# A change to a kernel

A Trainium2 kernel in raw Bass. Each change is traced through the code before it is run; then its result is given, and at the end why.

## The inputs

From the reference program:

~~~python
D_MODEL = 1024
BATCH = 1
SEQ = 512
DEPTH = 2
EPS = 1e-6
D_FF = 2816
RET_HEADS = 4
RET_DK = 128
RET_DV = 256
RET_QK = RET_HEADS * RET_DK
RET_V = RET_HEADS * RET_DV
RET_CHUNK = 128
ROPE_BASE = 10000.0
DIL_CONFIGS = ((128, 1), (512, 4), (2048, 16))
DIL_HEADS_PER_GROUP = 4
DIL_HEADS = DIL_HEADS_PER_GROUP * len(DIL_CONFIGS)
DIL_DH = 128
DIL_WIDTH = DIL_HEADS * DIL_DH
DIL_OUT = DIL_HEADS_PER_GROUP * DIL_DH
N_BUCKETS = 32
MAX_DISTANCE = 1024
NEG = -1e30
IN_SIZES = (RET_QK, RET_QK, RET_V, RET_V, DIL_WIDTH, DIL_WIDTH, DIL_WIDTH, D_MODEL, D_MODEL)
IN_WIDTH = sum(IN_SIZES)
IN_SPLITS = tuple(int(s) for s in np.cumsum(IN_SIZES)[:-1])
kernel_name = "hybrid_retention_dilated_macaron_encoder"
_drawn_inputs = setup_inputs
def setup_inputs(seed: int = 0) -> dict:
    key = jax.random.key(seed)
    ks = jax.random.split(key, 24)
    f32 = jnp.float32
    nrm = lambda k, shape, fan_in: jax.random.normal(k, shape, f32) * (fan_in ** -0.5)
    gain = lambda k, shape: 1.0 + 0.02 * jax.random.normal(k, shape, f32)
    decay_exp = (5.0 + jnp.arange(RET_HEADS, dtype=f32))[None, None, :] + \
        0.25 * jax.random.uniform(ks[9], (DEPTH, 2, RET_HEADS), f32)
    return {
        "x": jax.random.normal(ks[0], (BATCH, SEQ, D_MODEL), f32),
        "rel_bias": 0.2 * jax.random.normal(ks[1], (N_BUCKETS, DIL_HEADS), f32),
        "norm_ffn1": gain(ks[2], (DEPTH, D_MODEL)),
        "ffn1_gate": nrm(ks[3], (DEPTH, D_MODEL, D_FF), D_MODEL),
        "ffn1_up": nrm(ks[4], (DEPTH, D_MODEL, D_FF), D_MODEL),
        "ffn1_down": nrm(ks[5], (DEPTH, D_FF, D_MODEL), D_FF),
        "norm_mix": gain(ks[6], (DEPTH, D_MODEL)),
        "w_in": nrm(ks[7], (DEPTH, D_MODEL, IN_WIDTH), D_MODEL),
        "b_gate": 0.02 * jax.random.normal(ks[8], (DEPTH, 2 * D_MODEL), f32),
        "ret_decay_exp": decay_exp,
        "ret_norm": gain(ks[10], (DEPTH, RET_V)),
        "w_ret_o": nrm(ks[11], (DEPTH, RET_V, D_MODEL), RET_V),
        "dil_q_norm": gain(ks[12], (DEPTH, DIL_DH)),
        "dil_k_norm": gain(ks[13], (DEPTH, DIL_DH)),
        "w_dil_o": nrm(ks[14], (DEPTH, DIL_OUT, D_MODEL), DIL_OUT),
        "w_out": nrm(ks[15], (DEPTH, D_MODEL, D_MODEL), D_MODEL),
        "norm_ffn2": gain(ks[16], (DEPTH, D_MODEL)),
        "ffn2_gate": nrm(ks[17], (DEPTH, D_MODEL, D_FF), D_MODEL),
        "ffn2_up": nrm(ks[18], (DEPTH, D_MODEL, D_FF), D_MODEL),
        "ffn2_down": nrm(ks[19], (DEPTH, D_FF, D_MODEL), D_FF),
    }
def setup_inputs(seed=0):
    import zlib
    import numpy as np
    out = dict(_drawn_inputs(seed))
    spreads = {}
    factors = {'rel_bias': 3.463,
     'norm_ffn1': 3.932,
     'norm_mix': 2.862,
     'b_gate': 8.0,
     'ret_norm': 6.281,
     'dil_q_norm': 8.0,
     'dil_k_norm': 8.0,
     'norm_ffn2': 5.128}
    for name, (base, spread) in spreads.items():
        noise = np.random.default_rng([zlib.crc32(name.encode()), seed]).standard_normal(out[name].shape)
        drawn = base * np.exp(spread * noise) if base else spread * noise
        out[name] = __import__('jax').numpy.asarray(drawn.astype(out[name].dtype))
    for name, factor in factors.items():
        out[name] = (out[name] * factor).astype(out[name].dtype)
    return out
~~~

## The kernel

This version passes the check below. Parts that the changes do not touch are left out, as marked.

~~~python
import math
from typing import NamedTuple
import numpy as np
import concourse.bass as bass
from concourse import mybir
from contextlib import ExitStack
P = 128
SEQ, D_MODEL, DEPTH, D_FF = 512, 1024, 2, 2816
RET_HEADS, RET_DK, RET_DV = 4, 128, 256
DIL_GROUPS, DIL_HPG, DIL_DH = 3, 4, 128
N_BUCKETS, MAX_DISTANCE, EPS, NEG = 32, 1024, 1e-6, -1e30
KT = D_MODEL // P
NB = SEQ // P
# ... lines 14 to 16 left out
GROUPS = D_FF // GRP
PAIRS = (GROUPS - 1) // 2
NC, NT, WD = 2 * NB - 1, 2 * NB + 1, 2 * P
R_N = (0, 8, 16)
R_BG, R_RN, R_QN, R_KN, ROWS = 24, 40, 48, 49, 50
# ... lines 22 to 29 left out
MERGE_TILES = [2, 1, 1, 1, 1, 2, 8] + [2, 2, 8] * (KT - 2) + [8]
TILES = FFN_TILES + HEAD_TILES * RET_HEADS + MERGE_TILES + FFN_TILES
FFN_BASE = (0, len(FFN_TILES) + len(HEAD_TILES) * RET_HEADS + len(MERGE_TILES))
# ... lines 33 to 42 left out
def build(nc, x, rel_bias, norm_ffn1, ffn1_gate, ffn1_up, ffn1_down, norm_mix, w_in, b_gate, ret_decay_exp,
          ret_norm, w_ret_o, dil_q_norm, dil_k_norm, w_dil_o, w_out, norm_ffn2, ffn2_gate, ffn2_up, ffn2_down,
          c_ident, c_cos, c_sin, c_onehot, c_dist, c_sel, out):
# ... lines 46 to 48 left out
    x_spill = nc.dram_tensor("x_spill", [P, KT, SEQ], fp32, kind="Internal").ap()
    bias_diag = nc.dram_tensor("bias_diag", [DIL_GROUPS * DIL_HPG, NT * WD], fp32, kind="Internal")
    bias_full = nc.dram_tensor("bias_full", [P, DIL_HPG, NT, P], fp32, kind="Internal").ap()
    decay_diag = nc.dram_tensor("decay_diag", [DEPTH * RET_HEADS * NC, WD], fp32, kind="Internal")
    decay_full = nc.dram_tensor("decay_full", [P, DEPTH * RET_HEADS, NC, P], fp32, kind="Internal").ap()
# ... lines 54 to 59 left out
    with ctx:
        def sb(name, shape, dt=fp32):
            return ctx.enter_context(nc.sbuf_tensor(name, shape, dt))
        def sem(name):
            return ctx.enter_context(nc.semaphore(name))
# ... lines 65 to 67 left out
        xs = sb("xs", [P, KT, SEQ])
        h_hi = sb("h_hi", [P, KT, SEQ], f32r)
        h_lo = sb("h_lo", [P, KT, SEQ], f32r)
# ... lines 71 to 75 left out
        cos_r = sb("cos_r", [P, SEQ])
        sin_r = sb("sin_r", [P, SEQ])
        cos_t = sb("cos_t", [P, SEQ])
        sin_t = sb("sin_t", [P, SEQ])
        bias_sb = sb("bias_sb", [P, 1, NT, P])
# ... lines 81 to 83 left out
        ident = sb("ident", [P, P])
        ones = sb("ones", [P, 2])
        eps_c = sb("eps_c", [P, 1])
        params = sb("params", [P, DEPTH * ROWS])
        par = sb("par", [P, ROWS])
        gq = sb("gq", [P, 1])
        work = sb("work", [P, 17, SEQ])
        flat = work[:, :, :].rearrange("p t n -> p (t n)")
        def tiny(name, n=NB):
# ... lines 93 to 95 left out
        NQ = 2 * DIL_GROUPS * NB
# ... lines 97 to 99 left out
        relb = sb("relb", [N_BUCKETS + 1, 12])
        sel = sb("sel", [8, 56])
        dexp = sb("dexp", [8, 2])
        d_e, d_y, d_w, d_ln, d_d, d_s, d_s2, d_p, d_lg, d_m = (
            sb(f"d_{k}", [56, 2]) for k in ("e", "y", "w", "ln", "d", "s", "s2", "p", "lg", "m"))
        PB = [ctx.enter_context(nc.psum_tensor(f"proj{i}", [P, SEQ], fp32)) for i in range(4)]
        AB = [ctx.enter_context(nc.psum_tensor(f"acc{i}", [P, SEQ], fp32)) for i in range(4)]
        gate_s, sig, gated, hidden = (work[:, 2 * i:2 * i + 2, :] for i in range(4))
        n_sq, ssq = [work[:, 10, :], work[:, 11, :]], work[:, 12, :]
        ret_v = work[:, 0:2, :].rearrange("p t (b n) -> p (t b) n", n=RET_DV)
        silu = work[:, 2:4, :]
        dil_v = work[:, 4:7, :].rearrange("p g (b n) -> p g b n", n=P)
        s_sb = flat[:, 7 * SEQ:7 * SEQ + 768]
        p_t = flat[:, 7 * SEQ + 768:10 * SEQ]
        ret_pt = [work[:, 7, :], work[:, 8, :]]
        swap, rope_c = work[:, 10, :], work[:, 11, :]
        qk_sq = [work[:, 12, :], work[:, 13, :]]
        ret_og = [work[:, 10, :], work[:, 11, :]]
        ret_sq = [work[:, 9, :], work[:, 14, :]]
        v2_t = work[:, 15, :]
        mg_gate, mg_sigm = [work[:, 0:2, :], work[:, 10:12, :]], [work[:, 2:4, :], work[:, 12:14, :]]
# ... lines 121 to 131 stand in the diff
        dstep, d_exp, d_log, decay_done = sem("dstep"), sem("d_exp"), sem("d_log"), sem("decay_done")
        bias_out, decay_out, bias_exp, decay_exp = (sem(k) for k in ("bias_out", "decay_out", "bias_exp", "decay_exp"))
        raw_landed = [sem("raw_landed0"), sem("raw_landed1")]
        weights_hi, weights_lo, tiles_done = sem("weights_hi"), sem("weights_lo"), sem("tiles_done")
        par_ready, h_hi_ready, h_lo_ready = sem("par_ready"), sem("h_hi_ready"), sem("h_lo_ready")
        x_squared, ssq_added, norm_sum, norm_var = (sem(k) for k in ("x_squared", "ssq_added", "norm_sum", "norm_var"))
        norm_ln, norm_exp, norm_newton, norm_bcast = (sem(k) for k in ("norm_ln", "norm_exp", "norm_newton", "norm_bcast"))
        r_ready, rope_tables, r6_ready = sem("r_ready"), sem("rope_tables"), sem("r6_ready")
        gate_scaled, sig_ready, gated_ready, up_scaled = (sem(k) for k in ("gate_scaled", "sig_ready", "gated_ready", "up_scaled"))
        hidden_ready, hid_hi, hid_lo, ffn_x = (sem(k) for k in ("hidden_ready", "hid_hi", "hid_lo", "ffn_x"))
        x_spilled, x_restored = sem("x_spilled"), sem("x_restored")
        decay_landed, bias_landed = sem("decay_landed"), sem("bias_landed")
        swapped, rope_step, ret_v_ready, rg_scaled = (sem(k) for k in ("swapped", "rope_step", "ret_v_ready", "rg_scaled"))
        rg_sig, silu_ready, ret_s, ret_p, ret_pv = (sem(k) for k in ("rg_sig", "silu_ready", "ret_s", "ret_p", "ret_pv"))
        ret_o_read, ret_sum, ret_var, ret_ln, ret_exp, ret_newton, ret_bcast = (
            sem(k) for k in ("ret_o_read", "ret_sum", "ret_var", "ret_ln", "ret_exp", "ret_newton", "ret_bcast"))
        ret_y, ret_hi, ret_lo = sem("ret_y"), sem("ret_hi"), sem("ret_lo")
        qk_squared, qk_sum, qk_var, qk_ln, qk_exp, qk_newton = (
            sem(k) for k in ("qk_squared", "qk_sum", "qk_var", "qk_ln", "qk_exp", "qk_newton"))
        k_bcast, k_scaled, v01_ready, v2_scaled, v2_turned, v2_ready = (
            sem(k) for k in ("k_bcast", "k_scaled", "v01_ready", "v2_scaled", "v2_turned", "v2_ready"))
        dil_s, dil_biased, dil_max, dil_exp, dil_recip, dil_p = (
            sem(k) for k in ("dil_s", "dil_biased", "dil_max", "dil_exp", "dil_recip", "dil_p"))
        dil_t, dil_t_act, dil_t_dve, dil_pv, dil_hi, dil_lo = (
            sem(k) for k in ("dil_t", "dil_t_act", "dil_t_dve", "dil_pv", "dil_hi", "dil_lo"))
        mg_scaled, mg_sig, mg_y, mg_sum, mg_hi_ready, mg_lo_ready, mix_x = (
# ... lines 158 to 164 stand in the diff
                sp.wait_ge(weights_lo, u.index + 1)
                for dst, src in parts:
                    sp.dma_start(dst, src).then_inc(raw_landed[u.slot], 16)
            def slot(u, n=2048):
                return raw[:, u.slot:u.slot + 1, 0:n]
            def cols256(u, w, layer, col):
                v = slot(u).rearrange("p o (k c) -> p o k c", c=2 * P)
                load(u, [(v[:, :, k:k + 4, :], w[:, ds(layer, 1), k:k + 4, ds(col, 2 * P)]) for k in (0, 4)])
            def two_cols128(u, w, layer, col0, col1):
                v = slot(u).rearrange("p o (k c) -> p o k c", c=2 * P)
                load(u, [(v[:, :, :, 0:P], w[:, ds(layer, 1), :, ds(col0, P)]),
                         (v[:, :, :, P:2 * P], w[:, ds(layer, 1), :, ds(col1, P)])])
            def cols128(u, w, layer, col, kt):
                v = slot(u, kt * P).rearrange("p o (k c) -> p o k c", c=P)
                load(u, [(v[:, :, k:k + kt // 2, :], w[:, ds(layer, 1), k:k + kt // 2, ds(col, P)]) for k in (0, kt // 2)])
            def down_rows(u, w, layer, g):
                v = slot(u).rearrange("p o (k c) -> p o k c", c=D_MODEL)
                load(u, [(v[:, :, t:t + 1, :], w[:, ds(layer, 1), ds(2 * g + t, 1), :]) for t in (0, 1)])
            def ffn(l, f):
# ... lines 184 to 186 left out
                with sp.Fori(0, PAIRS) as i:
# ... lines 188 to 193 left out
            def head_units(l, n):
                at = lambda k: unit(l, HEAD_BASE + k, n, 8, 19)
                two_cols128(at(0), win_v, l, C_RQ + n * P, C_RK + n * P)
                cols256(at(1), win_v, l, C_RV + n * RET_DV)
                sp.wait_ge(ret_p, 4 * (4 * l + n) + FREE)
                sp.dma_start(decay_sb[:, :, :, :], decay_full[:, ds(4 * l + n, 1), :, :]).then_inc(decay_landed, 16)
                cols256(at(2), win_v, l, C_RG + n * RET_DV)
                for g in range(DIL_GROUPS):
                    col = 4 * g * P + n * P
                    two_cols128(at(3 + g), win_v, l, C_DQ + col, C_DK + col)
                cols128(at(6), win_v, l, C_DV + 8 * P + n * P, KT)
                two_cols128(at(7), win_v, l, C_DV + n * P, C_DV + 4 * P + n * P)
                sp.wait_ge(dil_biased, 12 * (4 * l + n) + FREE)
                sp.dma_start(bias_sb[:, :, :, :], bias_full[:, ds(n, 1), :, :]).then_inc(bias_landed, 16)
            def merge_gates(u, l, m):
                two_cols128(u, win_v, l, C_GR + m * P, C_GD + m * P)
            def merge_outs(u, l, m):
                v = slot(u, 1536).rearrange("p o (k c) -> p o k c", c=P)
                load(u, [(v[:, :, 0:8, :], reto_v[:, ds(l, 1), :, ds(m * P, P)]),
                         (v[:, :, 8:12, :], dilo_v[:, ds(l, 1), :, ds(m * P, P)])])
# ... lines 214 to 219 stand in the diff
                sp.wait_ge(bias_exp, 16 * 2 * DIL_HPG)
                with sp.Fori(0, RET_HEADS) as n:
                    head_units(l, n)
                merge_gates(unit(l, MERGE_BASE), l, 0)
                cols128(unit(l, MERGE_BASE + 1), reto_v, l, 0, KT)
                cols128(unit(l, MERGE_BASE + 2), win_v, l, C_GR + P, KT)
                cols128(unit(l, MERGE_BASE + 3), win_v, l, C_GD + P, KT)
                cols128(unit(l, MERGE_BASE + 4), dilo_v, l, 0, DIL_HPG)
                merge_outs(unit(l, MERGE_BASE + 5), l, 1)
                sp.wait_ge(x_spilled, 16 * (l + 1))
                sp.wait_ge(dil_s, 16 * (l + 1))
                sp.dma_start(xs[:, :, :], x_spill).then_inc(x_restored, 16)
                merge_wout(unit(l, MERGE_BASE + 6), l, 0)
                with sp.Fori(0, 3) as i:
                    for j in (0, 1):
                        at = lambda k: unit(l, MERGE_BASE + 7 + 3 * j + k, i, 6, 24)
                        merge_gates(at(0), l, 2 * i + j + 2)
                        merge_outs(at(1), l, 2 * i + j + 2)
                        merge_wout(at(2), l, 2 * i + j + 1)
                merge_wout(unit(l, MERGE_BASE + 25), l, 7)
                ffn(l, 1)
            sp.wait_ge(out_copied, 8)
            sp.dma_start(out.rearrange("(i r) d -> i r d", r=NB), x_tok).then_inc(stored, 16)
# ... lines 243 to 272 stand in the diff
        def _(pe):
            def three(o, s_hi, s_lo, m_hi, m_lo, start, stop):
                pe.matmul(o, s_hi, m_hi, start=start, stop=False)
                pe.matmul(o, s_hi, m_lo, start=False, stop=False)
                return pe.matmul(o, s_lo, m_hi, start=False, stop=stop)
            def begin(u):
                pe.wait_ge(weights_lo, u.index + 1 + LO_CREDIT)
            def tile_cols(u, bank, t, fresh=None, width=2 * P, between={}):
                for k in range(KT):
                    for step in between.get(k, ()):
                        step()
                    if fresh is not None:
                        pe.wait_ge(h_lo_ready, 8 * fresh + k + 1 + FREE)
                    c = k * width + t * P
                    last = three(bank[:, :], w_hi[:, u.slot, c:c + P], w_lo[:, u.slot, c:c + P],
                                 h_hi[:, k, :], h_lo[:, k, :], k == 0, k == KT - 1)
                last.then_inc(tiles_done, 1)
            def tile_tokens(u, bank, b):
                for k in range(KT):
                    c, t = k * 2 * P, slice(b * P, (b + 1) * P)
                    last = three(bank[:, 0:2 * P], h_hi[:, k, t], h_lo[:, k, t],
                                 w_hi[:, u.slot, c:c + 2 * P], w_lo[:, u.slot, c:c + 2 * P], k == 0, k == KT - 1)
                last.then_inc(tiles_done, 1)
            def norm_sums(N):
                pe.wait_ge(ssq_added, (KT - 1) * (N + 1))
                for b in range(NB):
                    last = pe.matmul(AB[0][:, b:b + 1], ssq[:, b * P:(b + 1) * P], ones[:, 0:1], start=True, stop=True)
                last.then_inc(norm_sum, 1)
            def spread(bank, col):
                for b in range(NB):
                    last = pe.matmul(bank[:, b * P:(b + 1) * P], col(b).to_broadcast([P, P]), ident[:, :],
                                     start=True, stop=True)
                return last
            def norm_spread(N):
                pe.wait_ge(norm_newton, 3 * N + 3)
                spread(AB[1], lambda b: r_col[:, b:b + 1]).then_inc(norm_bcast, 1)
            def ffn(l, f):
                base, q0, N = FFN_BASE[f], (2 * l + f) * GROUPS, 3 * l + 2 * f
                def gate(u, q, first=False):
                    begin(u)
                    for t in (0, 1):
                        pe.wait_ge(gate_scaled, 2 * q + t + 1)
                        tile_cols(u, PB[t], t, N if first else None)
                        if first:
                            (norm_sums, norm_spread)[t](N)
# ... lines 318 to 320 left out
                def down(u, q, half):
                    begin(u)
                    for m in range(KT):
# ... lines 324 to 335 left out
                with pe.Fori(0, PAIRS) as i:
# ... lines 337 to 355 left out
            def dil_turn(H, b):
# ... lines 357 to 359 left out
                for c in range(4):
                    pe.transpose(AB[2][:, c * P:(c + 1) * P], s_sb[:, c * P:(c + 1) * P], ident[:, :])
                for c in (4, 5):
                    last = pe.transpose(AB[1][:, (c - 2) * P:(c - 1) * P], s_sb[:, c * P:(c + 1) * P], ident[:, :])
                last.then_inc(dil_t, 1)
            def dil_values(H, b):
# ... lines 366 to 372 left out
                for a in range(NB):
# ... lines 374 to 383 left out
            def ret_values(H, a):
# ... lines 385 to 388 left out
                for e in (0, 1):
                    last = pe.matmul(AB[2 + e][:, :], ret_v[:, a, e * P:(e + 1) * P], ret_pt[a % 2], start=a == 0,
                                     stop=a == NB - 1)
                last.then_inc(ret_pv, 1)
            def qk_sums(H, i):
# ... lines 394 to 396 left out
                for b in range(NB):
# ... lines 398 to 400 left out
            def k_spread(H, g, bank):
                spread(bank, lambda b: rqk[:, (2 * g + 1) * NB + b:(2 * g + 1) * NB + b + 1]).then_inc(k_bcast, 1)
            def heads(l, n, prev, first=None):
# ... lines 404 to 493 left out
                for b in range(NB):
# ... lines 495 to 501 left out
                for b in range(NB):
                    last = pe.transpose(AB[2][:, b * P:(b + 1) * P], v2_t[:, b * P:(b + 1) * P], ident[:, :])
# ... lines 504 to 514 left out
            def merge(l):
# ... lines 516 to 535 left out
                def wout(u, M, half):
                    begin(u)
                    pe.wait_ge(mg_lo_ready, M + 1)
                    for m in range(KT):
# ... lines 540 to 543 left out
                M0, H = KT * l, 4 * l + 3
# ... lines 545 to 560 left out
                u = unit(l, MERGE_BASE + 3)
                begin(u)
                gate(u, M0 + 1, 1, 0, P, between={6: [turn(3)]})
                dil_values(H, 3)
                u = unit(l, MERGE_BASE + 4)
                begin(u)
                pe.wait_ge(dil_lo, 4 * (l + 1) + FREE)
                branch(u, M0, 1, 8, 12, 8)
                branches(unit(l, MERGE_BASE + 5), M0 + 1)
                wout(unit(l, MERGE_BASE + 6), M0, 0)
                with pe.Fori(0, 3) as i:
                    for j in (0, 1):
                        at = lambda k: unit(l, MERGE_BASE + 7 + 3 * j + k, i, 6, 24)
                        M = M0 + 2 * i + j + 1
                        gates(at(0), M + 1)
                        branches(at(1), M + 1)
                        wout(at(2), M, 1 - j)
# ... lines 578 to 592 stand in the diff
                    pe.wait_ge(ffn_x, m - 3)
                for r in range(NB):
                    last = pe.transpose(PB[m % 4][:, r * P:(r + 1) * P], x_tok[:, r, m * P:(m + 1) * P], ident[:, :])
                last.then_inc(x_transposed, 1)
            pe.wait_ge(ones_set, 1)
            pe.wait_ge(ffn_x, 8)
            with pe.Fori(0, DEPTH) as l:
                ffn(l, 0)
                heads(l, 0, False, 3 * l + 1)
                with pe.Fori(1, RET_HEADS) as n:
                    heads(l, n, True)
                merge(l)
                ffn(l, 1)
            pe.wait_ge(ffn_x, 8 + 8 * GROUPS * 2 * DEPTH)
            for r in range(NB):
                for half in (0, 1):
                    n = 2 * r + half
                    if n >= 4:
                        pe.wait_ge(out_copied, n - 3)
                    for m in range(4):
                        last = pe.transpose(AB[n % 4][:, m * P:(m + 1) * P], xs[:, 4 * half + m, r * P:(r + 1) * P], ident[:, :])
                    last.then_inc(out_turned, 1)
        @block.scalar
        def _(act):
            def split(u, n=2048):
                act.wait_ge(raw_landed[u.slot], 32 * (u.turn + 1))
                act.wait_ge(tiles_done, u.tile - u.before + FIRST_CREDIT)
                act.activation(w_hi[:, u.slot, 0:n], raw[:, u.slot, 0:n], ACT.Copy).then_inc(weights_hi, 1)
            def done(tile):
                act.wait_ge(tiles_done, tile + 1 + FIRST_CREDIT)
            def start_norm(N, k, x_ready):
                for m in range(KT):
# ... lines 625 to 627 left out
                    if m >= 3:
                        act.wait_ge(ssq_added, (KT - 1) * N + m - 2)
                    act.activation(n_sq[m % 2] if m else ssq, xs[:, m, :], ACT.Square).then_inc(x_squared, 1)
            def norm_factor(N):
                act.wait_ge(norm_var, N + 1)
                act.activation(n_ln[:, :], n_var[:, :], ACT.Ln).then_inc(norm_ln, 1)
                act.wait_ge(norm_ln, N + 1)
                act.activation(n_exp[:, :], n_ln[:, :], ACT.Exp, scale=-0.5).then_inc(norm_exp, 1)
            def norm_copy(N):
                act.wait_ge(norm_bcast, N + 1)
                act.activation(r_b[:, :], AB[1][:, :], ACT.Copy).then_inc(r_ready, 1)
            def ffn(l, f):
                base, q0, N = FFN_BASE[f], (2 * l + f) * GROUPS, 3 * l + 2 * f
# ... lines 641 to 649 left out
                norm_factor(N)
                norm_copy(N)
# ... lines 652 to 654 left out
                with act.Fori(0, PAIRS) as i:
# ... lines 656 to 683 left out
            def ret_values(H, b, tile, bank):
                done(tile)
                act.activation(ret_v[:, b, :], bank[:, 0:RET_DV], ACT.Copy, scale=r_col[:, b:b + 1]).then_inc(ret_v_ready, 1)
            def qk_tile(H, i, tile, bank):
                done(tile)
                act.activation(xs[:, i, :], bank[:, :], ACT.Copy,
# ... lines 690 to 692 left out
                act.activation(qk_sq[i % 2], bank[:, :], ACT.Square).then_inc(qk_squared, 1)
            def v01(H, b, tile, bank):
                done(tile)
                act.activation(dil_v[:, 0:2, b, :], bank[:, 0:2 * P].rearrange("p (g n) -> p g n", g=2), ACT.Copy,
                               scale=r_col[:, b:b + 1]).then_inc(v01_ready, 1)
            def heads(l, n, prev, first=None):
# ... lines 699 to 726 left out
                for e in (0, 1):
                    act.wait_ge(rope_step, 6 * H + 6)
                    act.wait_ge(rg_scaled, 2 * H + e + 1)
                    act.activation(work[:, 10 + e, :], silu[:, e, :], ACT.Sigmoid).then_inc(rg_sig, 1)
# ... lines 731 to 769 left out
            def merge(l):
                def gate(M, m, t, half):
                    act.wait_ge(mg_scaled, 2 * M + t + 1 + 2)
                    act.activation(mg_sigm[half][:, t, :], mg_gate[half][:, t, :], ACT.Sigmoid,
                                   bias=par[:, ds(m + R_BG + KT * t, 1)]).then_inc(mg_sig, 1)
# ... lines 775 to 777 left out
                M0, H = KT * l, 4 * l + 3
# ... lines 779 to 791 left out
                split(unit(l, MERGE_BASE + 5), 1536)
                for t in (0, 1):
                    gate(M0, 0, t, 0)
                for t in (0, 1):
                    gate(M0 + 1, 1, t, 1)
                merged_hi(M0, 0)
                split(unit(l, MERGE_BASE + 6), 1024)
                split(unit(l, MERGE_BASE + 7))
                merged_hi(M0 + 1, 1)
                with act.Fori(0, 3) as i:
                    for j in (0, 1):
                        at = lambda k: unit(l, MERGE_BASE + 7 + 3 * j + k, i, 6, 24)
                        M, m = M0 + 2 * i + j + 2, 2 * i + j + 2
                        split(at(1), 1536)
                        for t in (0, 1):
                            gate(M, m, t, j)
                        split(at(2), 1024)
                        split(at(3))
# ... lines 810 to 827 stand in the diff
            act.activation(d_ln[:, :], d_w[:, :], ACT.Ln).then_inc(d_log, 1)
# ... lines 829 to 836 stand in the diff
                act.wait_ge(par_ready, 2 * l + 1)
                act.activation(gq[:, :], par[:, R_QN:R_QN + 1], ACT.Copy, scale=DIL_DH ** -0.5).then_inc(par_ready, 1)
                split(unit(l, 0))
                start_norm(3 * l, 0, lambda m: (ffn_x, 8 * GROUPS * 2 * l + m + 1))
                ffn(l, 0)
                start_norm(3 * l + 1, 1, lambda m: (ffn_x, 8 * GROUPS * (2 * l + 1) + m + 1))
                act.dma_start(x_spill, xs[:, :, :]).then_inc(x_spilled, 16)
                heads(l, 0, False, 3 * l + 1)
                with act.Fori(1, RET_HEADS) as n:
                    heads(l, n, True)
                merge(l)
                start_norm(3 * l + 2, 2, lambda m: (mix_x, 8 * KT * (l + 1) - KT + m + 1 + 8))
                ffn(l, 1)
        @block.vector
        def _(dve):
            def split(u, n=2048):
                dve.wait_ge(weights_hi, u.index + 1)
# ... lines 854 to 857 left out
            def gained_lo(N, k, m):
                dve.wait_ge(h_hi_ready, 8 * N + m + 1)
                dve.scalar_tensor_tensor(h_lo[:, m, :], xs[:, m, :], par[:, R_N[k] + m:R_N[k] + m + 1],
                                         h_hi[:, m, :].bitcast(fp32), ALU.mult, ALU.subtract).then_inc(h_lo_ready, 1)
            def newton(y, y0, a, b, var, counter, at):
# ... lines 863 to 866 left out
                dve.scalar_tensor_tensor(y[:, :], b[:, :], 1.5, y0[:, :], ALU.add, ALU.mult).then_inc(counter, 1)
            def norm_factor(N):
                dve.wait_ge(norm_sum, N + 1)
                dve.tensor_scalar(n_var[:, :], AB[0][:, 0:NB], 1.0 / D_MODEL, EPS, ALU.mult, ALU.add).then_inc(norm_var, 1)
                dve.wait_ge(norm_exp, N + 1)
                newton(r_col, n_exp, n_a, n_b, n_var, norm_newton, 3 * N)
            def ffn(l, f, norm_after):
                base, q0, N = FFN_BASE[f], (2 * l + f) * GROUPS, 3 * l + 2 * f
# ... lines 875 to 892 left out
                def add_down(u, q, m):
                    done(u.tile + m)
                    dve.wait_ge(ffn_x, 8 * q + m + 1)
                    dve.scalar_tensor_tensor(xs[:, m, :], AB[m % 4][:, :], 0.5, xs[:, m, :], ALU.mult, ALU.add).then_inc(ffn_x, 1)
                split(unit(l, base + 1))
                norm_factor(N)
                dve.wait_ge(r_ready, N + 1)
# ... lines 900 to 902 left out
                with dve.Fori(0, PAIRS) as i:
                    for j in (0, 1):
# ... lines 905 to 910 left out
                        for m in range(KT):
# ... lines 912 to 916 left out
                for m in range(KT):
# ... lines 918 to 920 left out
                if norm_after is not None:
                    gained_lo(norm_after, 1, KT - 1)
            def dil_softmax(H, b):
# ... lines 924 to 926 left out
                for g, (c, n, bank, at, off) in enumerate(((0, 4 * P, AB[0], 0, (3 - b) * P), (4 * P, P, AB[1], 0, NC * P),
                                                           (5 * P, P, AB[1], P, (NC + 1) * P))):
                    q = 2 * g * NB + b
                    dve.scalar_tensor_tensor(s_sb[:, c:c + n], bank[:, at:at + n], rqk[:, q:q + 1], bias_f[:, off:off + n],
                                             ALU.mult, ALU.add).then_inc(dil_biased, 1)
# ... lines 932 to 948 left out
            def rope(H, i):
                dve.wait_ge(swapped, 4 * H + 2 * i + 2)
                dve.tensor_tensor(rope_c, PB[i][:, :], cos_r[:, :], ALU.mult).then_inc(rope_step, 1)
                dve.tensor_tensor(swap, swap, sin_r[:, :], ALU.mult).then_inc(rope_step, 1)
                dve.wait_ge(rope_step, 6 * H + 3 * i + 2)
                dve.tensor_tensor(xs[:, 6 + i, :], rope_c, swap, ALU.add).then_inc(rope_step, 1)
            def ret_decay(H, a):
                dve.wait_ge(ret_s, 4 * H + a + 1)
                if a >= 2:
                    dve.wait_ge(ret_pv, 4 * H + a - 1)
                dve.scalar_tensor_tensor(ret_pt[a % 2], AB[0][:, :], RET_DK ** -0.5, decay_f[:, (3 - a) * P:(7 - a) * P],
                                         ALU.mult, ALU.mult).then_inc(ret_p, 1)
            def heads(l, n, prev, first=None):
                H = 4 * l + n
                at = lambda k: unit(l, HEAD_BASE + k, n, 8, 19)
                T = at(0).tile
                split(at(1))
                if first is not None:
                    norm_factor(first)
                    dve.wait_ge(norm_newton, 3 * first + 3)
                    dve.tensor_copy(r6[:, :].rearrange("p (t b) -> p t b", b=NB),
                                    r_col[:, :].unsqueeze(1).to_broadcast([P, 6, NB])).then_inc(r6_ready, 1)
# ... lines 971 to 976 stand in the diff
                    dve.wait_ge(x_spilled, 16 * (l + 1))
                rope(H, 0)
                if prev:
                    dil_softmax(H - 1, 0)
                    dil_divide(H - 1, 0)
                rope(H, 1)
                if prev:
                    dil_copy(H - 1, 0)
                split(at(2))
                if prev:
                    dil_softmax(H - 1, 1)
                    dil_divide(H - 1, 1)
                    dil_copy(H - 1, 1)
                    dil_softmax(H - 1, 2)
                    dil_divide(H - 1, 2)
                split(at(3))
                done(T + 6)
# ... lines 994 to 1001 left out
                for e in (0, 1):
                    dve.wait_ge(rg_sig, 2 * H + e + 1)
                    dve.tensor_tensor(silu[:, e, :], silu[:, e, :], work[:, 10 + e, :], ALU.mult).then_inc(silu_ready, 1)
# ... lines 1005 to 1020 left out
                dve.tensor_scalar(t_var[:, :], AB[0][:, 0:NB], 1.0 / RET_DV, EPS, ALU.mult, ALU.add).then_inc(ret_var, 1)
# ... lines 1022 to 1025 left out
                dve.tensor_scalar(q_var[:, :], q_raw[:, :], EPS, None, ALU.add).then_inc(qk_var, 1)
# ... lines 1027 to 1039 left out
                for g, bank in enumerate((AB[1], AB[0], AB[2])):
                    dve.wait_ge(k_bcast, 3 * H + g + 1)
                    dve.tensor_tensor(xs[:, 2 * g + 1, :], xs[:, 2 * g + 1, :], bank[:, :], ALU.mult).then_inc(k_scaled, 1)
# ... lines 1043 to 1046 left out
            def merge(l):
# ... lines 1048 to 1050 left out
                def merged(tile0, tile1, M, half):
# ... lines 1052 to 1056 left out
                    dve.tensor_tensor(merged_t, mg_prod[:, 0, :], mg_prod[:, 1, :], ALU.add).then_inc(mg_sum, 1)
                    dve.wait_ge(mg_hi_ready, M + 1)
                    dve.tensor_tensor(mg_lo[:, half, :], merged_t, mg_hi[:, half, :].bitcast(fp32), ALU.subtract).then_inc(mg_lo_ready, 1)
                def add_out(u, M, m):
                    done(u.tile + m)
                    dve.wait_ge(mix_x, 8 * M + m + 1)
                    dve.tensor_tensor(xs[:, m, :], AB[m % 4][:, :], xs[:, m, :], ALU.add).then_inc(mix_x, 1)
                M0, H = KT * l, 4 * l + 3
# ... lines 1065 to 1090 left out
                for m in range(KT):
# ... lines 1092 to 1095 left out
                with dve.Fori(0, 3) as i:
                    for j in (0, 1):
# ... lines 1098 to 1103 left out
                        for m in range(KT):
                            if m == 4:
                                split(at(3))
                                merged(at(1).tile, at(1).tile + 1, M + 1, j)
                            add_out(at(2), M, m)
                split(unit(l, MERGE_BASE + 26))
                for m in range(KT):
                    add_out(unit(l, MERGE_BASE + 25), M0 + 7, m)
                    if m:
                        gained_lo(3 * l + 2, 2, m - 1)
                gained_lo(3 * l + 2, 2, KT - 1)
            dve.sem_inc(weights_lo, LO_CREDIT)
            for s in (gate_scaled, up_scaled, mg_scaled, mg_y):
                dve.sem_inc(s, 2)
            for s in (ret_p, dil_biased, ret_lo, dil_t_dve, dil_lo, h_lo_ready):
                dve.sem_inc(s, FREE)
            dve.sem_inc(mix_x, 8)
            dve.memset(ones[:, :], 1.0).then_inc(ones_set, 1)
# ... lines 1122 to 1129 stand in the diff
                dve.wait_ge(dstep, steps[0])
                steps[0] += 1
            dve.wait_ge(d_exp, 1)
            chain(dve.tensor_scalar(d_w[:, :], d_y[:, :], -1.0, 1.0, ALU.mult, ALU.add))
            chain(dve.tensor_scalar(d_d[:, :], d_y[:, :], -1.0, 2.0, ALU.mult, ALU.add))
# ... lines 1135 to 1145 stand in the diff
            chain(dve.tensor_tensor(d_ln[:, :], d_ln[:, :], d_lg[:, :], ALU.subtract))
            chain(dve.tensor_tensor(d_ln[:, :], d_ln[:, :], d_m[:, :], ALU.mult))
            chain(dve.tensor_tensor(d_lg[:, :], d_lg[:, :], d_ln[:, :], ALU.add))
            chain(dve.tensor_scalar(dpos, dist, 0.0, d_lg[:, 0:1], ALU.max, ALU.mult))
            chain(dve.tensor_scalar(dneg, dist, 0.0, d_lg[:, 1:2], ALU.min, ALU.mult))
            dve.tensor_tensor(dpos, dpos, dneg, ALU.subtract).then_inc(d_log, 1)
# ... lines 1152 to 1158 stand in the diff
            with dve.Fori(0, DEPTH) as l:
                split(unit(l, 0))
                dve.wait_ge(par_ready, 2 * l + 2)
                for m in range(KT):
                    gained_lo(3 * l, 0, m)
                ffn(l, 0, 3 * l + 1)
                heads(l, 0, False, 3 * l + 1)
                with dve.Fori(1, RET_HEADS) as n:
                    heads(l, n, True)
                merge(l)
                ffn(l, 1, None)
            for n in range(8):
                dve.wait_ge(out_turned, n + 1)
                dve.tensor_copy(x_tok[:, n // 2, (n % 2) * 512:(n % 2) * 512 + 512], AB[n % 4][:, :]).then_inc(out_copied, 1)
def rope_tables():
    half = RET_DK // 2
    inv = np.float32(10000.0) ** (-np.arange(half, dtype=np.float32) / np.float32(half))
# ... lines 1176 to 1180 left out
def bias_selection():
    sel = np.zeros((N_BUCKETS + 1, NT, WD), np.float32)
    nb = N_BUCKETS // 2
    for c in range(NT):
        for w in range(WD):
# ... lines 1186 to 1194 left out
            sel[(nb if rel > 0 else 0) + n, c, w] = 1.0
            sel[N_BUCKETS, c, w] = 0.0 if valid else NEG
    return sel.reshape(N_BUCKETS + 1, NT * WD)
def token_distances():
    w = np.arange(WD)[None, :] - (P - 1)
    d = (4 * w + (np.arange(NC)[:, None] - 3)).astype(np.float32)
    return np.tile(d, (DEPTH * RET_HEADS, 1))
def constants():
    cos, sin = rope_tables()
    return {"c_ident": np.eye(P, dtype=np.float32), "c_cos": cos, "c_sin": sin, "c_onehot": bias_selection(),
            "c_dist": token_distances(), "c_sel": np.repeat(np.eye(DEPTH * RET_HEADS, dtype=np.float32), NC, axis=1)}
_INS = ["x", "rel_bias", "norm_ffn1", "ffn1_gate", "ffn1_up", "ffn1_down", "norm_mix", "w_in", "b_gate", "ret_decay_exp",
        "ret_norm", "w_ret_o", "dil_q_norm", "dil_k_norm", "w_dil_o", "w_out", "norm_ffn2", "ffn2_gate", "ffn2_up",
        "ffn2_down"]
def kernel(**inputs):
# ... lines 1210 to 1214 left out
    args = {k.removeprefix("in_"): nc.dram_tensor(k, a.shape, mybir.dt.from_np(a.dtype), kind="ExternalInput").ap()
# ... lines 1216 to 1220 left out
~~~

## The check

Each version is built for the chip and then run in the instruction-level simulator with its race detector on. The run must end, and the outputs must be finite and agree with the reference within bounds. A version can fail by a data race, a semaphore race, a deadlock, NaN or inf, wrong values, a read of memory that it has not written, or a refusal by the build. The simulator fills memory that was never written with NaN and refuses most reads of bytes that still belong to an earlier tile.

## Change 1, to the kernel above

~~~diff
--- before.py
+++ after.py
@@ -121,11 +121,11 @@
         mg_prod, merged_t = work[:, 14:16, :], work[:, 16, :]
         x_tok = work[:, 0:8, :].rearrange("p t n -> p (t n)").rearrange("p (r d) -> p r d", r=NB)
         onehot = xs[0:N_BUCKETS + 1, 0:5, :].rearrange("p t n -> p (t n)")[:, 0:NT * WD]
-        bdiag = work[0:12, 8:13, :].rearrange("p t n -> p (t n)")[:, 0:NT * WD]
-        prow = work[0:DEPTH * ROWS, 13, 0:P]
-        dist = work[0:56, 14, 0:WD]
-        dpos, dneg = work[0:56, 15, 0:WD], work[0:56, 16, 0:WD]
-        consts_in, x_in, ones_set = sem("consts_in"), sem("x_in"), sem("ones_set")
+        bdiag = [work[0:12, t, :] for t in (8, 9, 13, 14, 15)]
+        prow = work[0:DEPTH * ROWS, 16, 0:P]
+        dist, dneg, dpos = cos_r[0:56, 0:WD], cos_r[0:56, WD:2 * WD], sin_r[0:56, 0:WD]
+        ident_in, x_in, ones_set = sem("ident_in"), [sem("x_in0"), sem("x_in1")], sem("ones_set")
+        bias_in, decay_in, params_in, rope_in = (sem(k) for k in ("bias_in", "decay_in", "params_in", "rope_in"))
         relb_one = sem("relb_one")
         params_t, params_ready, dexp_t = sem("params_t"), sem("params_ready"), sem("dexp_t")
         bias_mm, bias_evicted, x_transposed = sem("bias_mm"), sem("bias_evicted"), sem("x_transposed")
@@ -158,7 +158,6 @@
             sem(k) for k in ("mg_scaled", "mg_sig", "mg_y", "mg_sum", "mg_hi_ready", "mg_lo_ready", "mix_x"))
         out_turned, out_copied, stored = sem("out_turned"), sem("out_copied"), sem("stored")
         block = ctx.enter_context(nc.Block())
-        N_CONSTS = 7 + DEPTH + DEPTH * 7
         @block.sync
         def _(sp):
             def load(u, parts):
@@ -214,6 +213,12 @@
             def merge_wout(u, l, m):
                 v = slot(u, 1024).rearrange("p o (k c) -> p o k c", k=1)
                 load(u, [(v[:, :, :, c:c + 512], wout_v[:, ds(l, 1), ds(m, 1), c:c + 512]) for c in (0, 512)])
+            row = 0
+            for l in range(DEPTH):
+                for w in (norm_ffn1, norm_mix, norm_ffn2, b_gate, ret_norm, dil_q_norm, dil_k_norm):
+                    n = w.shape[1] // P
+                    sp.dma_start(prow[row:row + n, :], w[l].rearrange("(m p) -> m p", p=P)).then_inc(params_in, 16)
+                    row += n
             with sp.Fori(0, DEPTH) as l:
                 ffn(l, 0)
                 sp.wait_ge(decay_exp, 16 * DEPTH * RET_HEADS)
@@ -243,30 +248,45 @@
             sp.wait_ge(stored, 16)
         @block.gpsimd
         def _(pool):
+            for l in range(DEPTH):
+                pool.dma_start(dexp[4 * l:4 * l + 4, :], ret_decay_exp[l].rearrange("d h -> h d"),
+                               allow_slow_non_contiguous=True).then_inc(decay_in, 16)
+            pool.dma_start(sel[:, :], c_sel).then_inc(decay_in, 16)
+            pool.dma_start(dist, c_dist).then_inc(decay_in, 16)
+            pool.dma_start(relb[0:N_BUCKETS, :], rel_bias).then_inc(bias_in, 16)
+            pool.dma_start(onehot, c_onehot).then_inc(bias_in, 16)
+            pool.dma_start(cos_t[:, :], c_cos).then_inc(rope_in, 16)
+            pool.dma_start(sin_t[:, :], c_sin).then_inc(rope_in, 16)
             pool.wait_ge(bias_evicted, 5)
-            pool.dma_start(bias_diag.ap(), bdiag).then_inc(bias_out, 16)
-            pool.wait_ge(bias_out, 16)
+            for c in range(5):
+                w = min(512, NT * WD - 512 * c)
+                pool.dma_start(bias_diag.ap()[:, 512 * c:512 * c + w], bdiag[c][:, 0:w]).then_inc(bias_out, 16)
+            pool.wait_ge(decay_done, 1)
+            pool.dma_start(decay_diag.ap(), dpos).then_inc(decay_out, 16)
+            def add_squares(N):
+                for m in range(1, KT):
+                    pool.wait_ge(x_squared, KT * N + m + 1)
+                    if m >= 2:
+                        pool.wait_ge(ssq_added, (KT - 1) * N + m - 1)
+                    pool.tensor_tensor(ssq, ssq, n_sq[m % 2], ALU.add).then_inc(ssq_added, 1)
+            add_squares(0)
+            pool.wait_ge(weights_hi, 3)
+            pool.wait_ge(bias_out, 16 * 5)
             for j in range(DIL_HPG):
                 first = bass.AP(bias_diag, j * NT * WD + P - 1, [[WD, NC], [-1, P], [1, P]])
                 pool.dma_start(bias_full[:, j, 0:NC, :].rearrange("p c i -> c p i"), first).then_inc(bias_exp, 16)
                 rest = bass.AP(bias_diag, (DIL_HPG + j) * NT * WD + NC * WD + P - 1,
                                [[DIL_HPG * NT * WD + WD, 2], [-1, P], [1, P]])
                 pool.dma_start(bias_full[:, j, NC:NT, :].rearrange("p c i -> c p i"), rest).then_inc(bias_exp, 16)
-            pool.wait_ge(decay_done, 1)
-            pool.dma_start(decay_diag.ap(), dpos).then_inc(decay_out, 16)
             pool.wait_ge(decay_out, 16)
             for j in range(DEPTH * RET_HEADS):
                 src = bass.AP(decay_diag, j * NC * WD + P - 1, [[WD, NC], [-1, P], [1, P]])
                 pool.dma_start(decay_full[:, j, :, :].rearrange("p c i -> c p i"), src).then_inc(decay_exp, 16)
-            def add_squares(N):
-                for m in range(1, KT):
-                    pool.wait_ge(x_squared, KT * N + m + 1)
-                    if m >= 2:
-                        pool.wait_ge(ssq_added, (KT - 1) * N + m - 1)
-                    pool.tensor_tensor(ssq, ssq, n_sq[m % 2], ALU.add).then_inc(ssq_added, 1)
-            with pool.Fori(0, DEPTH) as l:
-                for k in range(3):
+            with pool.Fori(0, DEPTH - 1) as l:
+                for k in (1, 2, 3):
                     add_squares(3 * l + k)
+            add_squares(3 * DEPTH - 2)
+            add_squares(3 * DEPTH - 1)
             pool.wait_ge(bias_exp, 16 * 2 * DIL_HPG)
             pool.wait_ge(decay_exp, 16 * DEPTH * RET_HEADS)
         @block.tensor
@@ -578,15 +598,19 @@
                 wout(unit(l, MERGE_BASE + 25), M0 + 7, 1)
             pe.sem_inc(tiles_done, FIRST_CREDIT)
             pe.sem_inc(dil_pv, FREE)
-            pe.wait_ge(consts_in, 16 * N_CONSTS)
+            pe.wait_ge(decay_in, 16 * (DEPTH + 2))
+            pe.matmul(AB[1][0:56, 0:2], sel[:, :], dexp[:, :], start=True, stop=True).then_inc(dexp_t, 1)
+            pe.wait_ge(bias_in, 16 * 2)
             pe.wait_ge(relb_one, 1)
-            pe.matmul(AB[1][0:56, 0:2], sel[:, :], dexp[:, :], start=True, stop=True).then_inc(dexp_t, 1)
-            pe.transpose(AB[0][:, 0:DEPTH * ROWS], prow, ident[0:DEPTH * ROWS, 0:DEPTH * ROWS]).then_inc(params_t, 1)
             for c, bank in enumerate((PB[0], PB[1], PB[2], PB[3], AB[2])):
                 w = min(512, NT * WD - 512 * c)
                 pe.matmul(bank[0:12, 0:w], relb[:, :], onehot[:, 512 * c:512 * c + w], start=True, stop=True).then_inc(bias_mm, 1)
-            pe.wait_ge(x_in, 16)
+            pe.wait_ge(ident_in, 16)
+            pe.wait_ge(params_in, 16 * 7 * DEPTH)
+            pe.transpose(AB[0][:, 0:DEPTH * ROWS], prow, ident[0:DEPTH * ROWS, 0:DEPTH * ROWS]).then_inc(params_t, 1)
             for m in range(KT):
+                if m % 4 == 0:
+                    pe.wait_ge(x_in[m // 4], 16)
                 if m < 4:
                     pe.wait_ge(bias_evicted, m + 1)
                 else:
@@ -810,18 +834,10 @@
                         merged_hi(M, j)
                 split(unit(l, MERGE_BASE + 26))
             act.sem_inc(v01_ready, 4)
-            row = 0
-            for dst, src in ((ident[:, :], c_ident), (cos_t[:, :], c_cos), (sin_t[:, :], c_sin), (onehot, c_onehot),
-                             (dist, c_dist), (sel[:, :], c_sel), (relb[0:N_BUCKETS, :], rel_bias)):
-                act.dma_start(dst, src).then_inc(consts_in, 16)
-            for l in range(DEPTH):
-                act.dma_start(dexp[4 * l:4 * l + 4, :], ret_decay_exp[l].rearrange("d h -> h d"),
-                              allow_slow_non_contiguous=True).then_inc(consts_in, 16)
-                for w in (norm_ffn1, norm_mix, norm_ffn2, b_gate, ret_norm, dil_q_norm, dil_k_norm):
-                    n = w.shape[1] // P
-                    act.dma_start(prow[row:row + n, :], w[l].rearrange("(m p) -> m p", p=P)).then_inc(consts_in, 16)
-                    row += n
-            act.dma_start(x_tok, x[0].rearrange("(i r) d -> i r d", r=NB)).then_inc(x_in, 16)
+            act.dma_start(ident[:, :], c_ident).then_inc(ident_in, 16)
+            for c in (0, 1):
+                act.dma_start(x_tok[:, :, c * 512:(c + 1) * 512],
+                              x[0][:, c * 512:(c + 1) * 512].rearrange("(i r) d -> i r d", r=NB)).then_inc(x_in[c], 16)
             act.wait_ge(dstep, 1)
             act.activation(d_y[:, :], d_e[:, :], ACT.Exp, scale=-math.log(2.0)).then_inc(d_exp, 1)
             act.wait_ge(dstep, 2)
@@ -829,8 +845,6 @@
             act.wait_ge(d_log, 2)
             act.activation(dpos, dpos, ACT.Exp).then_inc(decay_done, 1)
             act.wait_ge(params_ready, 1)
-            act.wait_ge(bias_out, 16)
-            act.wait_ge(decay_out, 16)
             with act.Fori(0, DEPTH) as l:
                 act.wait_ge(h_lo_ready, 24 * l + FREE)
                 act.activation(par[:, :], params[:, ds(ROWS * l, ROWS)], ACT.Copy).then_inc(par_ready, 1)
@@ -971,6 +985,8 @@
                     dve.wait_ge(r6_ready, 2 * l + 1)
                     dve.tensor_tensor(rr6[:, :], r6[:, :], r6[:, :], ALU.mult).then_inc(r6_ready, 1)
                     dve.wait_ge(r_ready, first + 1)
+                    dve.wait_ge(rope_in, 16 * 2)
+                    dve.wait_ge(decay_out, 16)
                     dve.tensor_tensor(cos_r[:, :], cos_t[:, :], r_b[:, :], ALU.mult).then_inc(rope_tables, 1)
                     dve.tensor_tensor(sin_r[:, :], sin_t[:, :], r_b[:, :], ALU.mult).then_inc(rope_tables, 1)
                     dve.wait_ge(rope_tables, 2 * l + 2)
@@ -1122,8 +1138,6 @@
             dve.memset(relb[N_BUCKETS:N_BUCKETS + 1, :], 1.0).then_inc(relb_one, 1)
             dve.wait_ge(dexp_t, 1)
             dve.tensor_copy(d_e[:, :], AB[1][0:56, 0:2]).then_inc(dstep, 1)
-            dve.wait_ge(params_t, 1)
-            dve.tensor_copy(params[:, :], AB[0][:, 0:DEPTH * ROWS]).then_inc(params_ready, 1)
             steps = [2]
             def chain(ins):
                 ins.then_inc(dstep, 1)
@@ -1135,11 +1149,10 @@
             chain(dve.reciprocal(d_d[:, :], d_d[:, :]))
             chain(dve.tensor_tensor(d_s[:, :], d_y[:, :], d_d[:, :], ALU.mult))
             chain(dve.tensor_tensor(d_s2[:, :], d_s[:, :], d_s[:, :], ALU.mult))
-            chain(dve.tensor_scalar(d_p[:, :], d_s2[:, :], 1.0 / 19, 1.0 / 17, ALU.mult, ALU.add))
-            for odd in range(15, 0, -2):
-                chain(dve.tensor_tensor(d_p[:, :], d_p[:, :], d_s2[:, :], ALU.mult))
-                chain(dve.tensor_scalar(d_p[:, :], d_p[:, :], 1.0 / odd, None, ALU.add))
-            chain(dve.tensor_tensor(d_p[:, :], d_p[:, :], d_s[:, :], ALU.mult))
+            chain(dve.tensor_scalar(d_p[:, :], d_s2[:, :], 1.0 / 19, None, ALU.mult))
+            for odd in range(17, 1, -2):
+                chain(dve.scalar_tensor_tensor(d_p[:, :], d_p[:, :], 1.0 / odd, d_s2[:, :], ALU.add, ALU.mult))
+            chain(dve.scalar_tensor_tensor(d_p[:, :], d_p[:, :], 1.0, d_s[:, :], ALU.add, ALU.mult))
             chain(dve.tensor_scalar(d_lg[:, :], d_p[:, :], -2.0, None, ALU.mult))
             chain(dve.tensor_scalar(d_m[:, :], d_y[:, :], 0.5, None, ALU.is_gt))
             dve.wait_ge(d_log, 1)
@@ -1152,7 +1165,9 @@
             for c, bank in enumerate((PB[0], PB[1], PB[2], PB[3], AB[2])):
                 w = min(512, NT * WD - 512 * c)
                 dve.wait_ge(bias_mm, c + 1)
-                dve.tensor_copy(bdiag[:, 512 * c:512 * c + w], bank[0:12, 0:w]).then_inc(bias_evicted, 1)
+                dve.tensor_copy(bdiag[c][:, 0:w], bank[0:12, 0:w]).then_inc(bias_evicted, 1)
+            dve.wait_ge(params_t, 1)
+            dve.tensor_copy(params[:, :], AB[0][:, 0:DEPTH * ROWS]).then_inc(params_ready, 1)
             for m in range(KT):
                 dve.wait_ge(x_transposed, m + 1)
                 dve.tensor_copy(xs[:, m, :], PB[m % 4][:, :]).then_inc(ffn_x, 1)
~~~

### Trace

1. The hunks, in order:
   - Aliases: `bdiag` becomes five 12-row slices in work slots 8, 9, 13, 14, 15. `prow` moves to slot 16. `dist` and `dneg` move to `cos_r`, `dpos` to `sin_r`. `consts_in` is split into `ident_in`, `bias_in`, `decay_in`, `params_in`, `rope_in`, and `x_in` becomes a pair.
   - `N_CONSTS` is removed.
   - SP: the parameter DMAs into `prow` come first, incrementing `params_in`.
   - Pool: it issues the decay, bias and rope input DMAs, five `bias_diag` stores and the `decay_diag` store. Then come `add_squares(0)`, a wait on `weights_hi` 3, the expansions, and a reshaped `add_squares` loop.
   - PE: new waits and order for AB[1], PB[0..3], AB[2], AB[0].
   - ACT: only the `ident` DMA and two half-`x` DMAs; the waits on `bias_out` and `decay_out` are gone.
   - DVE: `heads` waits on `rope_in` and `decay_out`; the parameter copy moves later; the series uses fused operations; the bias eviction goes to `bdiag[c]`.

2. Input counts. `decay_in` gets DEPTH = 2 `dexp` DMAs plus `sel` and `dist`: 4 x 16 = 64, and PE waits `16 * (DEPTH + 2)` = 64. `bias_in` gets `relb` and `onehot`, 32, and PE waits 32. `rope_in` gets 32, and DVE waits 32. `params_in` gets 2 x 7 = 14 DMAs, 224, and PE waits `16 * 7 * DEPTH` = 224. `ident_in` gets 16. Every shared count is waited for in full, so the Trainium skill's DMA page warning about partial counts does not bite.

3. `prow` rows per layer: 8+8+8+16+8+1+1 = 50 = ROWS. Layer 0 fills rows 0..49, layer 1 rows 50..99, and PE transposes rows 0:100. All 100 are written. SP's `row`, `w`, `n` are plain Python names; the nested helpers take their own `w` and `n`. Closed.

4. Halves of `x`. The destination is `x_tok[:, :, c*512:(c+1)*512]` with shape [128,4,512], and the source rearranges to [128,4,512]. PE waits `x_in[0]` at m=0 and `x_in[1]` at m=4. Transposes for m=0..3 read columns 0..511, those for m=4..7 read 512..1023. `ident_in` is waited for before the first transpose, and the matmuls ahead of it do not use `ident`. Closed.

5. Does DVE read `dist` before it lands? DVE has no direct wait. PE waits `decay_in` 64, then its matmul increments `dexp_t`; DVE waits `dexp_t` before the whole chain. That orders the DMA before `tensor_scalar(dpos, dist, ...)`. Sizes: WD = 256, so `cos_r[0:56,0:256]` and `[256:512]` are disjoint inside SEQ = 512, and `dpos` fills 256 columns of `sin_r`.

6. Is `dpos` still being read when the rope table is written? ACT waits `d_log` 2, does the Exp and increments `decay_done`. Pool waits it and issues the store, which increments `decay_out`. The writes `tensor_tensor(cos_r...)` and `(sin_r...)` stand after `dve.wait_ge(decay_out, 16)`. The same chain proves the DVE reads of `dist` and `dneg` done, since the last subtract increments `d_log`. In layer 1 the counter is still 16. `cos_t` and `sin_t` are covered by `dve.wait_ge(rope_in, 16 * 2)`. Closed.

7. The bias chunks. NT*WD = 9*256 = 2304. Chunks c=0..3 have w=512, c=4 has w=256. DVE writes `bdiag[c][:, 0:w]` and increments `bias_evicted`; Pool waits 5, then stores `512*c : 512*c+w`, with 2304 as the last bound. Pool waits `bias_out` 80 = 5 x 16 before the DRAM reads. No column is missing.

8. ACT no longer waits for `bias_out`. Which writes can reach `bdiag` early? `start_norm(0)` writes `n_sq` slots 10, 11 and `ssq` slot 12; `bdiag` holds 8, 9, 13, 14, 15. The four FFN aliases `gate_s, sig, gated, hidden` cover slots 0..7. So the first FFN stays clear, as far as the printed aliases show; some FFN bodies are left out. The first users of 8, 9, 13, 14, 15 are head work: `ret_pt`, `qk_sq`, `ret_sq`, `v2_t`. SP waits `decay_exp` and `bias_exp` 128 before `head_units`, and Pool issued those expansions after `bias_out` 80. ACT then waits `raw_landed` for a head unit. That chain closes the reuse. Slot 16 is used as `merged_t` only in the merge, after `params_ready`.

9. Slots 0..7 hold `x_tok`. PE waits `ffn_x` 8 before the FFN, and the copies behind `ffn_x` follow every transpose. `onehot` in `xs` is read by the five bias matmuls; DVE overwrites `xs` only after `bias_mm` 5 and `x_transposed`. Closed.

10. PSUM. AB[1] takes the decay matmul and DVE reads it after `dexp_t`. PB[0..3] and AB[2] take bias chunks; x transpose m<4 waits `bias_evicted` m+1, and m>=4 waits `ffn_x` m-3. AB[0] is copied after `params_t`, now behind the bias evictions. Could `norm_sums` overwrite AB[0] first? It needs `ssq_added` 7, which needs ACT's squares, and ACT waits `params_ready` 1 before its loop. AB[1] is rewritten in `norm_spread`, after PE waits `ffn_x` 8, later than the `d_e` copy in DVE order. Closed.

11. Deadlock at start? DVE runs `d_e` copy (`dstep` 1), ACT Exp, DVE `d_w` (`dstep` 2), ACT Ln, the rest, then the final subtract. It then evicts bias chunks whose PE matmuls need only `bias_in`, `relb_one` and the decay input. The parameter copy needs the PE transpose, which waits on DVE only for `relb_one`, raised ahead of DVE's first wait. Pool waits `bias_evicted` 5 and `decay_done`, both without Pool's help. No cycle.

12. Does Pool's `weights_hi` 3 wait close a cycle? Before it, Pool finishes `add_squares(0)`, so `ssq_added` reaches 7 and the norm can run. The first FFN needs neither `bias_full` nor `decay_full`; SP waits for them only after `ffn(l, 0)`, which has more than three units. ACT's third split therefore can happen. Only ACT increments `weights_hi`, in order, and nothing clears it. Norm 1's additions come after Pool issues the expansions, without waiting for heads. Closed.

13. Norm indices. Direct N=0; `Fori(0, DEPTH - 1)` makes one trip, l=0, with N=1,2,3; then `3*DEPTH-2` = 4 and `3*DEPTH-1` = 5. All six norms appear once. For N=0, m=1 waits `x_squared` 2; m=7 waits 8 and `ssq_added` 6. For N=3, m=1 waits 26; for N=5, m=7 waits 48. These agree with ACT's eight per norm.

14. Series. Old: p = s2/19 + 1/17, then multiply and add for 15..1, then times s. New: p = s2/19; for 17,15,...,3, p = (p + 1/odd)*s2; last (p + 1)*s. For a three-term tail this gives ((s2/5+1/3)*s2+1)*s, the same polynomial. Each step is wrapped in `chain`, which waits for its own increment: `steps` starts at 2 after the `dstep` 1 copy, and each call adds one to both. ACT's waits use only 1 and 2, both before the shortened part. SBUF inputs all start in quadrant 0, so the vector page's held-quadrant hazard is absent.

15. Space and build. No SBUF tensor is added, and semaphores grow by a net five (seven new, two gone); the Trainium skill gives 256 per core, and the printed names stay well below. All input DMAs keep fp32, and the non-contiguous `dexp` load keeps its flag. DMAs from Pool, SP and ACT are plain ones.

16. Weighing. No fault is found on the printed lines. The riskiest new access is the rope table write onto `sin_r` while the decay store may read it, closed by `dve.wait_ge(decay_out, 16)`. Next is the head reuse of the `bdiag` slots, closed by SP's wait on `bias_exp`. The unseen FFN lines leave a small doubt. The forecast is a pass.

Verdict before the run: it passes the check (chance of passing: 88 in 100).

### Result

The version passed the check.

## Why change 1 passed

A near version deadlocked:

~~~text
DeadlockException: Deadlock detected!
simulate(): machine quiescent with 13 timeline(s) still parked — deadlock:
  Core 0: ACT waits for PL, PL waits for ACT.
  The program has branches, so an instruction said to be still to come may never run.
  Core 0: ACT is stuck at I-4635 (Activation, kernel.py:651): ssq_added (Sem132) is 0 and must be >= 1. PL I-764 (TensorTensor, kernel.py:283) would add 1, but comes 21 instructions after I-733, where PL is stuck; 20 more instructions would add to it.
[cut]
~~~

From that version to this one:

~~~diff
--- before.py
+++ after.py
@@ -262,6 +262,15 @@
                 w = min(512, NT * WD - 512 * c)
                 pool.dma_start(bias_diag.ap()[:, 512 * c:512 * c + w], bdiag[c][:, 0:w]).then_inc(bias_out, 16)
+            pool.wait_ge(decay_done, 1)
+            pool.dma_start(decay_diag.ap(), dpos).then_inc(decay_out, 16)
+            def add_squares(N):
+                for m in range(1, KT):
+                    pool.wait_ge(x_squared, KT * N + m + 1)
+                    if m >= 2:
+                        pool.wait_ge(ssq_added, (KT - 1) * N + m - 1)
+                    pool.tensor_tensor(ssq, ssq, n_sq[m % 2], ALU.add).then_inc(ssq_added, 1)
+            add_squares(0)
+            pool.wait_ge(weights_hi, 3)
             pool.wait_ge(bias_out, 16 * 5)
-            pool.wait_ge(weights_hi, 3)
             for j in range(DIL_HPG):
                 first = bass.AP(bias_diag, j * NT * WD + P - 1, [[WD, NC], [-1, P], [1, P]])
@@ -270,19 +279,13 @@
                                [[DIL_HPG * NT * WD + WD, 2], [-1, P], [1, P]])
                 pool.dma_start(bias_full[:, j, NC:NT, :].rearrange("p c i -> c p i"), rest).then_inc(bias_exp, 16)
-            pool.wait_ge(decay_done, 1)
-            pool.dma_start(decay_diag.ap(), dpos).then_inc(decay_out, 16)
             pool.wait_ge(decay_out, 16)
             for j in range(DEPTH * RET_HEADS):
                 src = bass.AP(decay_diag, j * NC * WD + P - 1, [[WD, NC], [-1, P], [1, P]])
                 pool.dma_start(decay_full[:, j, :, :].rearrange("p c i -> c p i"), src).then_inc(decay_exp, 16)
-            def add_squares(N):
-                for m in range(1, KT):
-                    pool.wait_ge(x_squared, KT * N + m + 1)
-                    if m >= 2:
-                        pool.wait_ge(ssq_added, (KT - 1) * N + m - 1)
-                    pool.tensor_tensor(ssq, ssq, n_sq[m % 2], ALU.add).then_inc(ssq_added, 1)
-            with pool.Fori(0, DEPTH) as l:
-                for k in range(3):
+            with pool.Fori(0, DEPTH - 1) as l:
+                for k in (1, 2, 3):
                     add_squares(3 * l + k)
+            add_squares(3 * DEPTH - 2)
+            add_squares(3 * DEPTH - 1)
             pool.wait_ge(bias_exp, 16 * 2 * DIL_HPG)
             pool.wait_ge(decay_exp, 16 * DEPTH * RET_HEADS)
~~~

The easiest place to break is Pool's order around `pool.wait_ge(weights_hi, 3)`. ACT's printed order is `split(unit(l, 0))`, which adds one to `weights_hi`, then `start_norm`, whose m = 3 step waits `ssq_added` ≥ (KT - 1)*0 + 3 - 2 = 1. Only Pool's `add_squares` adds to that counter.

In this version `add_squares(0)` stands before the `weights_hi` wait, so Pool delivers its seven additions first. ACT can then leave the norm and go on to later splits; some of those FFN lines are left out.

The near version waited for `weights_hi` 3 before every addition. Its message has ACT stuck at `ssq_added` 0 needing ≥ 1, and Pool stuck at I-733, 21 instructions ahead of I-764, which would add the 1. The message does not name Pool's wait, but it says that Pool waits for ACT. Of Pool's waits on ACT that far ahead of the addition, `decay_done` is raised before ACT's norm, so `weights_hi` 3 is left, and printed code gives ACT one split before that norm. The "20 more" instructions match the old loop body, 3 x 7 = 21 additions.

The rule comes from the code and the message: a wait placed ahead of a producer must not need a count that the producer's consumer can reach only behind its own wait for that producer. The peeled call is balanced by one loop trip for norms 1, 2, 3 and direct calls for 4 and 5.

On a chip. No chip run of this version is shown, and a pass in the simulator leaves that open.

The trace in hindsight. The forecast was right. No step's conclusion is false. Step 11's "without Pool's help" is loose: Pool's own DMAs raise `bias_in` and `decay_in`, on which `bias_evicted` and `decay_done` depend, but they stand ahead of those waits, so no cycle follows. Step 12 decided it: it puts `add_squares(0)` before the `weights_hi` wait and asks whether the norm and the third split can proceed. Step 13 supports it: N = 0, then 1, 2, 3, then 4 and 5, with waits 26 and 48 recounted. Step 16 ranks the `sin_r` reuse first, although the near version's run shows the Pool order to be the fragile place. Steps 8 and 12 rest partly on left-out FFN and head lines; the pass settles those doubts for the simulator only.

To carry over. When a wait on another engine's progress is put into a queue to delay DMAs, list what that engine must receive from the same queue before it can reach the count, and check that those instructions stand ahead of the wait, with peeled loop indices recounted.
